# A change to a kernel

A Trainium2 kernel in Tile. Each change is traced through the code before it is run; then its result is given, and at the end why.

## The inputs

From the reference program:

~~~python
D_MODEL = 1024
BATCH = 1
SEQ = 1024
DEPTH = 1
D_MIX = D_MODEL
ATT_WIDTH = D_MIX // 2
POOL_WIDTH = D_MIX - ATT_WIDTH
HEAD_DIM = 64
N_HEADS = ATT_WIDTH // HEAD_DIM
IDX_HEADS = 4
IDX_DIM = 64
IDX_ROPE_DIM = 32
INDEX_TOPK = 256
POOL_WINDOWS = (2, 4, 8, 16)
N_POOL_GROUPS = len(POOL_WINDOWS)
POOL_CH = POOL_WIDTH // N_POOL_GROUPS
D_FF = 2816
ROPE_THETA = 10000.0
NORM_EPS = 1e-6
Q_BLOCK = 128
IN_SPLITS = (ATT_WIDTH, ATT_WIDTH, ATT_WIDTH, IDX_HEADS * IDX_DIM, IDX_DIM, IDX_HEADS, POOL_WIDTH)
IN_COLS = sum(IN_SPLITS)
kernel_name = "hybrid_dsa_multiscale_pool_macaron"
_drawn_inputs = setup_inputs
def setup_inputs(seed: int = 0) -> dict:
    key = jax.random.key(seed)
    ks = jax.random.split(key, 20)
    f32 = jnp.float32
    def nrm(k, shape, fan_in):
        return jax.random.normal(k, shape, f32) * fan_in ** -0.5
    def gain(k, shape):
        return 1.0 + 0.02 * jax.random.normal(k, shape, f32)
    L = DEPTH
    return {
        "x": jax.random.normal(ks[0], (BATCH, SEQ, D_MODEL), f32),
        "ffn1_norm": gain(ks[1], (L, D_MODEL)),
        "ffn1_w_gate": nrm(ks[2], (L, D_MODEL, D_FF), D_MODEL),
        "ffn1_w_up": nrm(ks[3], (L, D_MODEL, D_FF), D_MODEL),
        "ffn1_w_down": nrm(ks[4], (L, D_FF, D_MODEL), D_FF),
        "mix_norm": gain(ks[5], (L, D_MODEL)),
        "w_in": nrm(ks[6], (L, D_MODEL, IN_COLS), D_MODEL),
        "q_norm": gain(ks[7], (L, HEAD_DIM)),
        "k_norm": gain(ks[8], (L, HEAD_DIM)),
        "pool_w": nrm(ks[9], (L, N_POOL_GROUPS, POOL_CH, POOL_CH), POOL_CH),
        "pool_scale": 0.5 + 0.05 * jax.random.normal(ks[10], (L, POOL_WIDTH), f32),
        "w_out": nrm(ks[11], (L, D_MIX, D_MODEL), D_MIX),
        "ffn2_norm": gain(ks[12], (L, D_MODEL)),
        "ffn2_w_gate": nrm(ks[13], (L, D_MODEL, D_FF), D_MODEL),
        "ffn2_w_up": nrm(ks[14], (L, D_MODEL, D_FF), D_MODEL),
        "ffn2_w_down": nrm(ks[15], (L, D_FF, D_MODEL), D_FF),
    }
def setup_inputs(seed=0):
    import zlib
    import numpy as np
    out = dict(_drawn_inputs(seed))
    spreads = {}
    factors = {'ffn1_norm': 5.196, 'mix_norm': 5.07, 'q_norm': 8.0, 'k_norm': 8.0, 'ffn2_norm': 7.59}
    for name, (base, spread) in spreads.items():
        noise = np.random.default_rng([zlib.crc32(name.encode()), seed]).standard_normal(out[name].shape)
        drawn = base * np.exp(spread * noise) if base else spread * noise
        out[name] = __import__('jax').numpy.asarray(drawn.astype(out[name].dtype))
    for name, factor in factors.items():
        out[name] = (out[name] * factor).astype(out[name].dtype)
    return out
~~~

## The kernel

This version passes the check below. Parts that the changes do not touch are left out, as marked.

~~~python
from contextlib import ExitStack, nullcontext
import numpy as np
import concourse.bass as bass
import concourse.tile as tile
from concourse import mybir
from concourse.masks import make_identity
from concourse._compat import with_exitstack
F32 = mybir.dt.float32
F32R = mybir.dt.float32r
BF16 = mybir.dt.bfloat16
I32 = mybir.dt.int32
AF = mybir.ActivationFunctionType
ALU = mybir.AluOpType
AX = mybir.AxisListType
S = 1024
D = 1024
DFF = 2816
HALF = 512
NK = D // 128
NF = DFF // 128
NH = 8
HD = 64
NEG = -1e30
DIAG = -1e38
TOPK = 256
EPS = 1e-6
C_Q, C_K, C_V, C_I, C_U = 0, 512, 1024, 1536, 1860
N_I = 324
HIGH = 10_000_000
NPIECE = 56
@with_exitstack
def hybrid_layer(ctx: ExitStack, tc: tile.TileContext, x, ffn1_norm, ffn1_w_gate, ffn1_w_up,
# ... lines 33 to 35 left out
    sb = ctx.enter_context(tc.tile_pool(name="sb", bufs=1))
    pp = ctx.enter_context(tc.tile_pool(name="pp", bufs=1, space=bass.MemoryType.PSUM))
    dr = ctx.enter_context(tc.tile_pool(name="dr", bufs=1, space=bass.MemoryType.DRAM))
    BUFS = {"XA": 4, "XB": 4, "x8": 4, "w": 5, "qm": 2, "a": 4, "bw": 3, "R": 4, "sc": 4, "mk": 6, "t": 2,
            "st": 4, "sel": 1, "sm": 3, "st2": 1}
    PBUFS = {"fg": 3, "pv": 1, "ba": 2, "bt": 2}
    uid = [0]
    def t(tag, shape, dt=F32, role=None):
        uid[0] += 1
        return sb.tile(shape, dt, name=f"{role or tag}{uid[0]}", tag=tag, bufs=BUFS.get(tag, 1))
    def bank(tag, role=None):
        uid[0] += 1
        return pp.tile([128, 512], F32, name=f"{role or tag}{uid[0]}", tag=tag, bufs=PBUFS[tag])
    def f(ap):
        return ap.bitcast(F32)
    last_pe = [None]
    last_sp = [None]
    last_raw = [None]
    def mm(o, lhs, rhs, start, stop, goes_on=False):
        last_pe[0] = nc.tensor.matmul(o, lhs, rhs, start=start, stop=stop, skip_group_check=goes_on).ins
    def turn(o, src):
        last_pe[0] = nc.tensor.transpose(o, src, ident).ins
    def mm3(o, lh, ll, rh, rl, start, stop):
        mm(o, lh, rh, start, False)
        mm(o, lh, rl, False, False)
        mm(o, ll, rh, False, stop)
    ident = sb.tile([128, 128], F32, name="ident")
    make_identity(nc, ident)
    diag = sb.tile([128, 128], F32, name="diag")
    gains = sb.tile([128, 3, NK], F32, name="gains")
    pscale = sb.tile([128, 4], F32, name="pscale")
    gqk = sb.tile([128, 2, 2, HD], F32, name="gqk")
    ki = sb.tile([128, S], F32R, name="ki")
    wi = sb.tile([128, 8, 4], F32, name="wi")
    halo = sb.tile([128, 4, 16], F32, name="halo")
    mhalf = sb.tile([128, 8], F32, name="mhalf")
    nc.vector.memset(mhalf, -0.5)
    nc.vector.memset(halo, 0.0)
    q_dr = [dr.tile([4, 2, 128, 2, 256], F32, name=f"q_dr{h}") for h in range(2)]
    qi_dr = [[dr.tile([4, HD, 2, 128], F32, name=f"qi_dr{h}_{i}") for i in range(4)] for h in range(2)]
    k_dr = dr.tile([4, 128, 2, S], F32, name="k_dr")
    v_dr = dr.tile([S, NH, 2, HD], F32, name="v_dr")
    m_dr = [dr.tile([NK, 128, 2, HALF], F32, name=f"m_dr{h}") for h in range(2)]
    x_dr = [dr.tile([HALF, D], F32, name=f"x_dr{h}") for h in range(2)]
    a_dr = dr.tile([NF, 128, S], F32, name="a_dr")
    p_dr = [dr.tile([128, 2, 512], F32, name=f"p_dr{i}") for i in range(NPIECE)]
    xs = [None, None]
    def new_x(h):
        xs[h] = [t("x8", [128, 2, D]) for _ in range(2)]
    def x_at(h, i):
        return xs[h][i // 2][:, i % 2]
    def load_x(h, n=2):
        new_x(h)
        for i in range(0, 4, n):
            r0 = h * HALF + i * 128
            nc.sync.dma_start(xs[h][i // 2][:, i % 2:i % 2 + n],
                              x[0, r0:r0 + n * 128].rearrange("(i p) c -> p i c", p=128))
    def park_x(h):
        for i in range(2):
            nc.sync.dma_start(x_dr[h][i * 256:(i + 1) * 256].rearrange("(i p) c -> p i c", p=128), xs[h][i])
    def fetch_x(h):
        new_x(h)
        for i in range(2):
            nc.sync.dma_start(xs[h][i], x_dr[h][i * 256:(i + 1) * 256].rearrange("(i p) c -> p i c", p=128))
    def bcast(ap, n):
        return bass.AP(tensor=ap.tensor, offset=ap.offset, ap=[[0, 128], [1, n]])
    def load_gains():
        for i, g in enumerate((ffn1_norm, mix_norm, ffn2_norm)):
            nc.sync.dma_start(gains[:, i], g[0].rearrange("(k p) -> p k", p=128))
    def load_consts():
        nc.sync.dma_start(diag, c_diag)
        nc.sync.dma_start(pscale, pool_scale[0].rearrange("(g p) -> p g", p=128))
        for i, g in enumerate((q_norm, k_norm)):
            nc.sync.dma_start(gqk[:, i, 0], bcast(g, HD))
            nc.sync.dma_start(gqk[:, i, 1, :32], bcast(g[0, 32:], 32))
            nc.sync.dma_start(gqk[:, i, 1, 32:], bcast(g[0, :32], 32))
    def rstd_of(ss, n, width):
        r = t("st", [128, 8])
        nc.gpsimd.tensor_scalar(r[:, :n], ss, 1.0 / width, EPS, op0=ALU.mult, op1=ALU.add)
        nc.gpsimd.tensor_tensor(r[:, :n], r[:, :n], mhalf[:, :n], op=ALU.pow)
        return r
    def normed(h, i, tag="sc"):
        xi = t(tag, [128, D])
        junk = t("mk", [128, D], BF16)
        ss = t("st", [128, 8])
        nc.scalar.activation(junk, x_at(h, i), AF.Square, accum_out=ss[:, :1])
        r = rstd_of(ss[:, :1], 1, D)
        nc.vector.tensor_scalar(xi, x_at(h, i), r[:, :1], None, op0=ALU.mult)
        return xi
    def normed_in_place(h, i):
        xi = x_at(h, i)
        junk = t("mk", [128, D], BF16)
        ss = t("st", [128, 8])
        nc.scalar.activation(junk, xi, AF.Square, accum_out=ss[:, :1])
        r = rstd_of(ss[:, :1], 1, D)
        nc.vector.tensor_scalar(xi, xi, r[:, :1], None, op0=ALU.mult)
        return xi
    def norm_transposed(h, which, region, home="sc", tags=("ba", "bt")):
        hT = [t("X" + region, [128, 4, HALF], F32R) for j in range(4)]
        xn = []
        for i in range(4):
            xn.append(normed(h, i, home))
            yield 2.5
        for k in range(NK):
            ps = bank(tags[k % 2])
            for i in range(4):
                turn(ps[:, i * 128:(i + 1) * 128], xn[i][:, k * 128:(k + 1) * 128])
            hi, lo = hT[k // 4][:, k % 4], hT[2 + k // 4][:, k % 4]
            g = gains[:, which, k:k + 1]
            nc.scalar.activation(hi, ps, AF.Copy, scale=g)
            nc.vector.scalar_tensor_tensor(lo, ps, g, f(hi), op0=ALU.mult, op1=ALU.subtract)
            yield 0.8
        return [hT[k // 4][:, k % 4] for k in range(NK)], [hT[2 + k // 4][:, k % 4] for k in range(NK)]
    def split(hi, lo, src, eng):
        nc.scalar.copy(hi, src)
        eng.tensor_sub(lo, src, f(hi))
    def rows(ap, n0, n1, c0, c1):
        return ap[0, n0 * 128:n1 * 128, c0:c1].rearrange("(k p) c -> p k c", p=128)
    def mixer_pieces():
        for which in range(3):
            for k in range(NK):
                yield rows(w_in, k, k + 1, (C_Q, C_K, C_V)[which], (C_Q, C_K, C_V)[which] + 512)
        for k in range(NK):
            yield rows(w_in, k, k + 1, C_I, C_I + N_I)
        for g in range(4):
            for kk in range(2):
                yield rows(w_in, 4 * kk, 4 * kk + 4, C_U + g * 128, C_U + (g + 1) * 128)
        for k in range(NK):
            for c in range(2):
                yield rows(w_out, k, k + 1, c * 512, (c + 1) * 512)
    P_QKV, P_I, P_U, P_O = 0, 24, 32, 40
    pieces = enumerate(mixer_pieces())
    def make_piece():
        i, src = next(pieces, (None, None))
        if src is None:
            return
        a, b = src.shape[1:]
        raw = t("mk", [128, 512], role="praw")
        nc.sync.dma_start(raw[:, :a * b].rearrange("p (a b) -> p a b", a=a), src)
        part = [t("mk", [128, 512], F32R, "p") for _ in range(2)]
        with tc.high_priority(offset=HIGH):
            split(part[0][:, :a * b], part[1][:, :a * b], raw[:, :a * b], nc.gpsimd)
        for l in range(2):
            nc.sync.dma_start(p_dr[i][:, l, :a * b], f(part[l][:, :a * b]))
    def get_piece(i, n=512):
        w = t("bw", [128, 2, 512], F32R)
        last_sp[0] = nc.sync.dma_start(f(w[:, :, :n]), p_dr[i][:, :, :n]).ins
        return w[:, :, :n]
    def norm_blocks(which):
        small = iter(["R"] * 4 + ["bw"] * 3 + ["a"] * 4 + ["sc"])
        def operand(p):
            if p in "1267":
                x = t("XA" if p in "12" else "XB", [128, 4, HALF], F32R, "B")
                return [x[:, k] for k in range(4)]
            x = [t(next(small), [128, 2, HALF], F32R, "B") for _ in range(2)]
            return [x[k // 2][:, k % 2] for k in range(4)]
        B = {p: (operand(p), operand(p)) for p in "1267543"}
        def turned(h, k):
            ps = bank("bt" if k % 2 else "ba")
            for i in range(4):
                turn(ps[:, i * 128:(i + 1) * 128], xn[i][:, k * 128:(k + 1) * 128])
            return ps, gains[:, which, k:k + 1]
        xn = [normed_in_place(0, i) for i in range(4)]
        for k in range(NK):
            ps, g = turned(0, k)
            hi, lo = (b[k % 4] for b in B["12"[k // 4]])
            nc.scalar.activation(hi, ps, AF.Copy, scale=g)
            nc.vector.scalar_tensor_tensor(lo, ps, g, f(hi), op0=ALU.mult, op1=ALU.subtract)
        yield B
        xn = [normed_in_place(1, i) for i in range(4)]
        b22, t1 = ([t(tag, [128, 2, 512], role=role) for _ in range(2)] for tag, role in (("qm", "b22"), ("w", "t1")))
        b22, t1 = ([x[k // 2][:, k % 2] for k in range(4)] for x in (b22, t1))
        t3 = []
        for k in range(4):
            ps, g = turned(1, 4 + k)
            nc.scalar.activation(b22[k], ps, AF.Copy, scale=g)
            ps, g = turned(1, k)
            nc.vector.scalar_tensor_tensor(t1[k], ps, g, f(B["1"][0][k]), op0=ALU.mult, op1=ALU.subtract)
            t3.append(t("mk", [128, 512], role="t3"))
            nc.vector.scalar_tensor_tensor(t3[k], ps, g, b22[k], op0=ALU.mult, op1=ALU.subtract)
            nc.gpsimd.tensor_sub(t1[k], t1[k], f(B["1"][1][k]))
        for k in range(4):
            split(B["5"][0][k], B["5"][1][k], t1[k], nc.vector)
        for k in range(4):
            split(B["7"][0][k], B["7"][1][k], t3[k], nc.vector)
        yield
        for k in range(4):
            nc.gpsimd.tensor_sub(t1[k], b22[k], t1[k])
            split(B["6"][0][k], B["6"][1][k], t1[k], nc.vector)
        for k in range(4):
            split(B["3"][0][k], B["3"][1][k], b22[k], nc.vector)
        for k in range(4):
            nc.vector.tensor_sub(b22[k], f(B["2"][0][k]), t1[k])
            nc.gpsimd.tensor_add(b22[k], b22[k], f(B["2"][1][k]))
            split(B["4"][0][k], B["4"][1][k], b22[k], nc.vector)
        yield
    def first_blocks(W, tags):
        out = {}
        for p, k in (("1", 0), ("2", 4)):
            raw = t("t", [128, 4, 128], role="raw0")
            nc.sync.dma_start(raw, rows(W, k, k + 4, 0, 128))
            out[p] = t(tags[k // 4], [128, 2, 4, 128], F32R, "w0")
            with tc.high_priority(offset=HIGH):
                split(out[p][:, 0], out[p][:, 1], raw, nc.vector)
        return out
    def quad(W, j, which="1675243"):
        raw = t("x8", [128, NK, 256])
        for k in range(0, NK, 4):
# ... lines 244 to 257 left out
        return out
    def product(o, w, b, first):
        for k in range(4):
            mm(o, w[:, 0, k], b[0][k], first and k == 0, False, not first)
            mm(o, w[:, 0, k], b[1][k], False, False, not first)
            mm(o, w[:, 1, k], b[0][k], False, k == 3, not first)
# ... lines 264 to 273 left out
        home = {"1": 0, "2": 0, "6": 1, "7": 2, "4": 2, "5": 3, "3": 3}
        done = set()
        def finish(c, src):
            if gate:
                nc.scalar.activation(g[c], src, AF.Silu)
            else:
                nc.vector.scalar_tensor_tensor(g[c], src, 0.5, g[c], op0=ALU.mult, op1=ALU.mult)
                ff, col = 2 * j + int(c[0]) - 1, (int(c[1]) - 1) * HALF
                nc.sync.dma_start(a_out[ff, :, col:col + HALF], g[c])
        def c22():
            nc.vector.tensor_add(u3, u3, b[3])
            finish("22", u3)
        def add21():
            nc.vector.tensor_add(c21, u2, b[2])
            finish("21", c21)
        def add12():
            nc.vector.tensor_add(u2, u2, b[3])
            finish("12", u2)
# ... lines 292 to 311 left out
    def expand(which, wg, wu, a_out, each=None):
        state = {}
        load_x(0, 1)
        load_gains()
        early = [first_blocks(wg, ("w", "w")), first_blocks(wu, ("w", "sc"))]
        load_x(1, 1)
        stages = norm_blocks(which)
        B = next(stages)
        nxt = None
        for j in range(NF // 2):
            steps = [None, None]
            if j == 0:
                for n in range(2):
                    steps[n] = blocks(n == 0, 0, state, a_out)
                    steps[n]("1", early[n], B)
                    steps[n]("2", early[n], B)
                next(stages)
                nxt = quad(wg, 0, "57634")
                next(stages)
            for up in range(2):
                w = nxt
                step = steps[up] or blocks(not up, j, state, a_out)
                order = "57634" if j == 0 else "1675243"
                for n, p in enumerate(order):
                    if n == len(order) - 1:
                        if not up:
                            nxt = quad(wu, j, "57634" if j == 0 else "1675243")
                        elif j + 1 < NF // 2:
                            nxt = quad(wg, j + 1)
                    step(p, w, B)
            if each is not None:
                for _ in range(6):
                    each()
    GROUPS = [range(k, min(k + 4, NF)) for k in range(0, NF, 4)]
    subs = [(nc.vector,)]
    nsplit = [0]
    def split_shared(hi, lo, src):
        nsplit[0] += 1
        with tc.high_priority(offset=HIGH):
            split(hi, lo, src, subs[0][nsplit[0] % len(subs[0])])
# ... lines 352 to 361 left out
    def down_group(h, gr, acts, wd, scale, done=None):
        n = len(gr)
        for c in range(2):
            cols = slice(c * 512, (c + 1) * 512)
            wts = down_weights(wd, gr, c)
            for i in range(4):
# ... lines 368 to 380 left out
                yield 0.68 * n
    def down(h, a_in, wd):
        for gr in GROUPS:
            n = len(gr)
            raw = t("XB", [128, 4, 512], role="rawa")
            nc.sync.dma_start(raw[:, :n], a_in[gr[0]:gr[0] + n, :, h * HALF:(h + 1) * HALF].rearrange("k p c -> p k c"))
            acts = []
            for j in range(n):
                a = t("a", [128, 2, 512], F32R)
                split_shared(a[:, 0], a[:, 1], raw[:, j])
                acts.append(a)
            yield from down_group(h, gr, acts, wd, 1.0)
    def ffn(h, hT, wg, wu, wd, done):
        hi, lo = hT
        def expand2(ff, W):
            wts = []
            for k0 in range(0, NK, 4):
                raw = t("R", [128, 4, 256], role="rawe")
                last_raw[0] = nc.sync.dma_start(raw, rows(W, k0, k0 + 4, ff * 128, (ff + 2) * 128)).ins
                wts.append(raw)
            for e in range(2):
                ps = bank("fg")
                for k0 in range(0, NK, 4):
                    w = t("w", [128, 2, 4, 128], F32R)
                    split_shared(w[:, 0], w[:, 1], wts[k0 // 4][:, :, e * 128:(e + 1) * 128])
                    for k in range(4):
                        mm3(ps, w[:, 0, k], w[:, 1, k], hi[k0 + k], lo[k0 + k], k0 + k == 0, k0 + k == NK - 1)
                yield ps
        pend = None
        for gr in GROUPS:
            acts = []
            for ff in range(gr[0], gr[-1] + 1, 2):
                s2 = []
                for pg in expand2(ff, wg):
                    s = t("t", [128, 512], role="silu")
                    with tc.high_priority(offset=HIGH):
                        nc.scalar.activation(s, pg, AF.Silu)
                    s2.append(s)
                    yield 5.4
                if pend is not None:
                    yield from down_group(*pend)
                    pend = None
                for s, pu in zip(s2, expand2(ff, wu)):
                    a = t("a", [128, 2, 512], F32R)
                    with tc.high_priority(offset=HIGH):
                        nc.vector.tensor_mul(s, s, pu)
                        nc.scalar.copy(a[:, 0], s)
                        subs[0][-1].tensor_sub(a[:, 1], s, f(a[:, 0]))
                    acts.append(a)
                    yield 5.4
            pend = (h, gr, acts, wd, 0.5, done)
        yield from down_group(*pend)
    def out_proj(h, region, last):
        mt = {}
        for k in (4, 5, 6, 7, 0, 1, 2):
            if k % 2 == 0:
                pair = t("X" + region, [128, 2, 2, HALF], F32R)
                n = 1 if k == 2 else 2
                nc.gpsimd.dma_start(pair[:, :n].rearrange("p k l c -> p k (l c)"),
                                    m_dr[h][k:k + n].rearrange("k p l c -> p k (l c)"))
            mt[k] = [pair[:, k % 2, l] for l in range(2)]
        mt[3] = last
        for c in range(2):
            banks = [bank(tag, "op") for tag in ("ba", "ba", "bt", "bt")]
            for n, k in enumerate((4, 5, 6, 7, 0, 1, 2, 3)):
                with tc.issue_after(last_raw[0]) if c == 0 and n >= 3 else nullcontext():
                    wt = get_piece(P_O + 2 * k + c)
                hi, lo = mt[k]
                for i in range(4):
                    tok = slice(i * 128, (i + 1) * 128)
                    mm3(banks[i], hi[:, tok], lo[:, tok], wt[:, 0], wt[:, 1], n == 0, n == NK - 1)
                if c == 0 and n == 5:
                    with tc.issue_after(last_sp[0]):
                        fetch_x(h)
                yield 0.0
            for i in range(4):
                xo = x_at(h, i)[:, c * 512:(c + 1) * 512]
                nc.vector.tensor_add(xo, banks[i], xo)
            yield 1.0
    def proj(hT, first, n, rounds=(("ba", "ba", "bt", "bt"),)):
        hi, lo = hT
        banks = []
        for tags in rounds:
            some = [bank(tag, "pj") for tag in tags]
            for k in range(NK):
                wt = get_piece(first + k, n)
                for i, b in enumerate(some, len(banks)):
                    tok = slice(i * 128, (i + 1) * 128)
                    mm3(b[:, :n], hi[k][:, tok], lo[k][:, tok], wt[:, 0], wt[:, 1], k == 0, k == NK - 1)
            banks += some
        return banks
    def rope_tables(h):
        cs = t("mk", [128, 4, 2, HD])
        nc.sync.dma_start(cs, c_rope[h])
        return cs
    def index_proj(h, hT, cs):
        banks = proj(hT, P_I, N_I)
        for i in range(4):
            g = 4 * h + i
            s = t("sc", [128, D])
            nc.scalar.copy(s[:, 512:512 + N_I], banks[i][:, :N_I])
            r = s[:, 512:832].rearrange("p (h d) -> p h d", d=HD)
            o = s[:, 0:320].rearrange("p (h d) -> p h d", d=HD)
            m = t("mk", [128, 512])[:, :160].rearrange("p (h d) -> p h d", d=32)
            sh = [128, 5, 2, 16]
            cv = cs[:, i, 0].rearrange("p (a b two) -> p a b two", a=2, two=2)[:, :, :, 0]
            cv = cv[:, None].to_broadcast(sh)
            ns = cs[:, i, 1].rearrange("p (a b two) -> p a b two", a=2, two=2)[:, :, :, 0]
            nc.vector.tensor_mul(o[:, :, 0:32].rearrange("p h (a b) -> p h a b", a=2),
                                 r[:, :, 0:32].rearrange("p h (a b) -> p h a b", a=2), cv)
            nc.vector.tensor_mul(m[:, :, 0:16], r[:, :, 16:32], ns[:, 0:1].to_broadcast([128, 5, 16]))
            nc.vector.tensor_mul(m[:, :, 16:32], r[:, :, 0:16], ns[:, 1:2].to_broadcast([128, 5, 16]))
            nc.vector.tensor_add(o[:, :, 0:32], o[:, :, 0:32], m)
            nc.scalar.copy(o[:, :, 32:64], r[:, :, 32:64])
            nc.scalar.copy(s[:, 320:384], s[:, 256:320])
            nc.scalar.mul(wi[:, g], s[:, 832:836], 2.0 ** -4)
            ps = bank("pv", "it")
            for j in range(3):
                turn(ps[:, j * 128:(j + 1) * 128], s[:, j * 128:(j + 1) * 128])
            q2 = t("mk", [128, 2, 2, 128], F32R)
            pq = ps[:, :256].rearrange("p (a c) -> p a c", a=2)
            nc.scalar.copy(q2[:, :, 0], pq)
            nc.vector.tensor_sub(q2[:, :, 1], pq, f(q2[:, :, 0]))
            nc.sync.dma_start(qi_dr[h][i].rearrange("(a h) d l c -> (h d) a (l c)", a=2),
                              f(q2).rearrange("p a l c -> p a (l c)"))
            k2, pk = ki[:, g * 128:(g + 1) * 128], ps[:, 256:384]
            nc.scalar.copy(k2, pk)
            nc.vector.tensor_sub(k2[64:], pk[64:], f(k2[64:]))
            yield 3.0
    def qk_proj(h, hT, cs, which):
        banks = proj(hT, P_QKV + 8 * which, 512)
        for i in range(4):
            s = t("sc", [128, D], role="qk")
            tab = t("st2", [128, 2, HD])
            nc.gpsimd.tensor_mul(tab, gqk[:, which], cs[:, i])
            n = s[:, 512:].rearrange("p (h d) -> p h d", d=HD)
            o = s[:, :512].rearrange("p (h d) -> p h d", d=HD)
            with tc.high_priority(offset=HIGH):
                nc.scalar.copy(s[:, 512:], banks[i])
            nc.scalar.activation(s[:, :512], s[:, 512:], AF.Square)
            ss = t("st", [128, 8])
            nc.vector.reduce_sum(ss, o, axis=AX.X)
            r = rstd_of(ss, 8, HD)
            nc.vector.tensor_mul(n, n, r[:, :, None].to_broadcast([128, NH, HD]))
            m = t("mk", [128, 512], role="qm").rearrange("p (h d) -> p h d", d=HD)
            nc.vector.tensor_mul(o, n, tab[:, 0:1].to_broadcast([128, NH, HD]))
            nc.gpsimd.tensor_mul(m[:, :, 0:32], n[:, :, 32:64], tab[:, 1:2, 0:32].to_broadcast([128, NH, 32]))
            nc.gpsimd.tensor_mul(m[:, :, 32:64], n[:, :, 0:32], tab[:, 1:2, 32:64].to_broadcast([128, NH, 32]))
            nc.vector.tensor_add(o, o, m)
            pt = bank("pv", "qt")
            for p in range(4):
                turn(pt[:, p * 128:(p + 1) * 128], s[:, p * 128:(p + 1) * 128])
            hi, lo = t("mk", [128, 512], F32R), t("mk", [128, 512], F32R)
            nc.scalar.copy(hi, pt)
            nc.vector.tensor_sub(lo, pt, f(hi))
            for l, v in enumerate((hi, lo)):
                if which:
                    dst = k_dr[:, :, l, h * HALF + i * 128:h * HALF + (i + 1) * 128]
                else:
                    dst = q_dr[h][:, i // 2, :, l, i % 2 * 128:(i % 2 + 1) * 128]
                nc.sync.dma_start(dst.rearrange("a p c -> p a c"), f(v).rearrange("p (a c) -> p a c", a=4))
            yield 0.0
    def v_proj(h, hT):
        banks = proj(hT, P_QKV + 16, 512)
        for i in range(4):
            hi, lo = t("mk", [128, 512], F32R), t("mk", [128, 512], F32R)
            nc.scalar.copy(hi, banks[i])
            nc.vector.tensor_sub(lo, banks[i], f(hi))
            for l, v in enumerate((hi, lo)):
                nc.sync.dma_start(v_dr[h * HALF + i * 128:h * HALF + (i + 1) * 128, :, l], f(v).rearrange("p (h d) -> p h d", d=HD))
            yield 0.0
    def pool_mixer(h, hT):
        hi, lo = hT
        tiles = []
        for g in range(4):
            ps = bank("bt", "pu")
            for kk in range(2):
                wt = get_piece(P_U + 2 * g + kk).rearrange("p l (a b) -> p l a b", a=4)
                for k in range(4):
                    mm3(ps, wt[:, 0, k], wt[:, 1, k], hi[4 * kk + k], lo[4 * kk + k],
                        kk == 0 and k == 0, kk == 1 and k == 3)
            pwt = t("mk", [128, 144])
            pw, count = pwt[:, :128], pwt[:, 128:]
            nc.sync.dma_start(pw, pool_w[0, g])
            nc.sync.dma_start(count, bcast(c_count[0, g * 16:], 16))
            po = bank("pv", "po")
            ut = t("sc", [128, D])
            nc.scalar.copy(ut[:, 16:528], ps)
            nc.scalar.copy(ut[:, 0:16], halo[:, g])
            nc.scalar.copy(halo[:, g], ut[:, 512:528])
            win = 2 << g
            for c in range(2):
                u = ut[:, 256 * c:256 * c + 272]
                bufs = [ut[:, 528:800], t("mk", [128, 512])[:, :272]]
                cur, w, b = u, 1, 0
                while w < win:
                    nxt = bufs[b]
                    nc.gpsimd.tensor_add(nxt[:, 2 * w - 1:], cur[:, 2 * w - 1:], cur[:, w - 1:272 - w])
                    cur, w, b = nxt, 2 * w, 1 - b
                o = bufs[b]
                if h == 0 and c == 0:
                    nc.vector.tensor_mul(cur[:, 16:32], cur[:, 16:32], count)
                    nc.vector.scalar_tensor_tensor(o[:, 32:], cur[:, 32:], 1.0 / win, u[:, 32:],
                                                   op0=ALU.mult, op1=ALU.subtract)
                    nc.vector.tensor_sub(o[:, 16:32], cur[:, 16:32], u[:, 16:32])
                else:
                    nc.vector.scalar_tensor_tensor(o[:, 16:], cur[:, 16:], 1.0 / win, u[:, 16:],
                                                   op0=ALU.mult, op1=ALU.subtract)
                mm(po[:, 256 * c:256 * c + 256], pw, o[:, 16:], True, True)
            m = t("sc", [128, 2, 512], F32R)
            nc.scalar.activation(m[:, 0], po, AF.Copy, scale=pscale[:, g:g + 1])
            nc.vector.scalar_tensor_tensor(m[:, 1], po, pscale[:, g:g + 1], f(m[:, 0]),
                                           op0=ALU.mult, op1=ALU.subtract)
            nc.sync.dma_start(m_dr[h][4 + g], f(m))
            yield 0.0
    def scores(h, i, sc):
        g = 4 * h + i
        n2 = (g // 2 + 1) * 256
        qi = t("qm", [128, 4, 256], F32R)
        for l in range(2):
            nc.gpsimd.dma_start(qi[l * 64:(l + 1) * 64], qi_dr[h][i].rearrange("h d l c -> d h (l c)"))
        for c0 in range(0, n2, 512):
            cw = min(512, n2 - c0)
            o = sc[:, c0:c0 + cw]
            for hd in range(4):
                b = bank("ba")
                for l in range(2):
                    mm(b[:, :cw], qi[:, hd, l * 128:(l + 1) * 128], ki[:, c0:c0 + cw], l == 0, l == 1)
                w = wi[:, g, hd:hd + 1]
                if hd == 0:
                    nc.vector.tensor_scalar(o, b[:, :cw], 0.0, w, op0=ALU.max, op1=ALU.mult)
                else:
                    r = t("mk", [128, 512])
                    nc.scalar.activation(r[:, :cw], b[:, :cw], AF.Relu)
                    nc.vector.scalar_tensor_tensor(o, r[:, :cw], w, o, op0=ALU.mult, op1=ALU.add)
                yield 0.55
        d = sc[:, g * 128:(g + 1) * 128]
        nc.vector.scalar_tensor_tensor(d, diag, DIAG, d, op0=ALU.mult, op1=ALU.add)
    def top_masks(h, tiles, sc, masks):
        m = len(tiles)
        ns = [(4 * h + i + 1) * 128 for i in tiles]
        d = m // 2
        dve, act = slice(0, d), slice(d, m)
        st = t("sel", [128, 8, 4], I32)
        c, cx, taken = (st[:, i, :m] for i in range(3))
        cnt, th, t1, mag, goal = (f(st[:, i, :m]) for i in range(3, 8))
        def count(j, op, thr):
            nc.vector.tensor_scalar(masks[j][:, :ns[j]], sc[j][:, :ns[j]], thr, None, op0=op, op1=ALU.add,
                                    accum_out=cnt[:, j:j + 1])
        def counted(op, thr):
            for j in range(m):
                count(j, op, thr[:, j:j + 1])
        for j in range(m):
            count(j, ALU.is_ge, 0.0)
            nc.vector.memset(goal[:, j:j + 1], float(TOPK) if j < d else float(2 * TOPK - ns[j]))
        nc.vector.tensor_scalar(taken, cnt, float(TOPK), None, op0=ALU.is_ge)
        nc.vector.memset(c[:, dve], -1)
        nc.vector.memset(cx[:, dve], 0)
        nc.vector.memset(c[:, act], 0x7FFFFFFF)
        nc.vector.memset(cx[:, act], -0x80000000)
        nc.vector.copy_predicated(c, taken, cx)
        nc.vector.tensor_scalar(c, c, 1 << 30, None, op0=ALU.bitwise_xor)
        for bit in range(30, -1, -1):
            for j in range(d, m):
                nc.scalar.activation(masks[j][:, :ns[j]], sc[j][:, :ns[j]], AF.Sign, bias=f(c[:, j:j + 1]),
                                     accum_out=cnt[:, j:j + 1])
            if bit:
                nc.vector.tensor_scalar(cx, c, 1 << (bit - 1), None, op0=ALU.bitwise_xor)
            for j in range(d):
                count(j, ALU.is_ge, f(c[:, j:j + 1]))
            nc.vector.tensor_tensor(taken, cnt, goal, op=ALU.is_lt)
            nc.vector.scalar_tensor_tensor(c, taken, bit, cx if bit else c, op0=ALU.logical_shift_left,
                                           op1=ALU.bitwise_xor)
            yield 0.0
        nc.vector.tensor_scalar(th[:, act], f(c[:, act]), -1.0, None, op0=ALU.mult)
        nc.vector.tensor_copy(th[:, dve], f(c[:, dve]))
        nc.vector.tensor_scalar(t1, th, -1.0, None, op0=ALU.mult)
        nc.vector.tensor_max(mag, th, t1)
        nc.vector.scalar_tensor_tensor(t1, mag, 0.625 * 2.0 ** -23, th, op0=ALU.mult, op1=ALU.add)
        counted(ALU.is_ge, t1)
        nc.vector.tensor_scalar(taken, cnt, float(TOPK), None, op0=ALU.is_ge)
        nc.vector.copy_predicated(th, taken, t1)
        nc.vector.scalar_tensor_tensor(th, mag, 2.0 ** -126, th, op0=ALU.is_ge, op1=ALU.mult)
        counted(ALU.is_gt, th)
        nc.vector.tensor_scalar(cnt, cnt, -2.0, 2.0 * TOPK, op0=ALU.mult, op1=ALU.add)
        for j in range(m):
            n, n2 = ns[j], (ns[j] + 255) // 256 * 256
            e, k, s = t("mk", [128, S], BF16)[:, :n], masks[j][:, :n], sc[j][:, :n]
            nc.vector.tensor_scalar(e, s, th[:, j:j + 1], None, op0=ALU.is_equal)
            nc.vector.tensor_tensor_scan(s, e, e, 0.0, op0=ALU.add, op1=ALU.add)
            nc.vector.scalar_tensor_tensor(e, s, cnt[:, j:j + 1], e, op0=ALU.is_le, op1=ALU.mult)
            nc.vector.tensor_add(k, k, e)
            nc.vector.tensor_scalar(k, k, 0.0, NEG, op0=ALU.is_equal, op1=ALU.mult)
            if n2 > n:
                nc.gpsimd.memset(masks[j][:, n:n2], NEG)
            yield 0.0
    def causal_mask(i, m):
        if i:
            nc.gpsimd.memset(m[:, :128], 0.0)
        else:
            nc.gpsimd.memset(m[:, 128:256], NEG)
        nc.vector.tensor_scalar(m[:, i * 128:(i + 1) * 128], diag, NEG, None, op0=ALU.mult)
    def attention(h, masks, region):
        n_k = (h + 1) * HALF
        def load_kv(hp):
# ... lines 686 to 693 left out
        def load_q(hp, ql):
            qt = t("qm", [128, 2, 512], F32R)
            src = q_dr[h][hp, ql].rearrange("(a d) l c -> d a (l c)", a=2)
            for l in range(2):
                nc.gpsimd.dma_start(qt[l * 64:(l + 1) * 64], src)
            return qt.rearrange("p a (l c) -> p a l c", l=2)
# ... lines 700 to 722 left out
        slot = [0]
# ... lines 724 to 746 left out
        for hp in range(4):
            ks, vt = load_kv(hp)
            mo = t("mk", [128, HALF], role="o")
            for ql in range(2):
                nk = 512 * h + 256 * ql + 256
                qt = load_q(hp, ql)
                for hd in range(2):
# ... lines 754 to 757 left out
                    last = ql == 1 and hd == 1
                    def pend(hd=hd, ql=ql, nk=nk, sm=sm, vt=vt, mo=mo, hp=hp, last=last):
                        values(hd, ql, nk, sm, vt, mo)
                        if last:
                            parts = [t("mk", [128, HALF], F32R, "mo") for _ in range(2)]
                            split(parts[0], parts[1], mo, nc.gpsimd)
                            if hp == 3:
                                return parts
                            for l in range(2):
                                nc.sync.dma_start(m_dr[h][hp, :, l], f(parts[l]))
        last = pend()
        yield 14.0 if h else 4.0
        return last
    def both(a, b, ratio, want):
        due = 0.0
        for _ in a:
            yield want
            due += ratio
            while due >= 1.0:
                due -= 1.0
                w = next(b, None)
                if w is not None:
                    yield w
        yield from b
    def chain(*parts):
        for p in parts:
            yield from p
    strict = [False]
    LAG = 2
    def fill(main, other):
        due, marks = 0.0, []
        while True:
            try:
                due += next(main)
            except StopIteration as e:
                return e.value
            marks.append(last_pe[0])
            mark = marks[max(0, len(marks) - 1 - LAG)]
            while due > 0.0:
                with tc.issue_after(mark) if strict[0] else nullcontext():
                    got = next(other, None)
                due = 0.0 if got is None else due - got
    def rest(other):
        for _ in other:
            pass
    def mixer(h, region):
        hT = yield from norm_transposed(h, 1, region)
        park_x(h)
        cs = rope_tables(h)
        yield from index_proj(h, hT, cs)
        masks = t("x8", [128, 4, S], BF16)
        masks = [masks[:, i] for i in range(4)]
        todo = [i for i in range(4) if 4 * h + i >= 2]
        sc = {}
        for n, i in enumerate(todo):
            if h and n < 2:
                sc[i] = t("sc", [128, S])
            else:
                if n % 2 == 0:
                    two = t("x8" if h else "XB", [128, 2, S])
                sc[i] = two[:, n % 2]
        for i in todo:
            yield from scores(h, i, sc[i])
        for i in range(4):
            if i not in todo:
                causal_mask(i, masks[i])
        yield from both(chain(pool_mixer(h, hT), qk_proj(h, hT, cs, 1), qk_proj(h, hT, cs, 0), v_proj(h, hT)),
                        top_masks(h, todo, [sc[i] for i in todo], [masks[i] for i in todo]), *((2.2, 10.0) if h else (3.5, 3.0)))
        strict[0] = True
        last = yield from attention(h, masks, region)
        yield from out_proj(h, region, last)
    expand(0, ffn1_w_gate, ffn1_w_up, a_dr, make_piece)
    load_x(0)
    load_x(1)
    load_consts()
    rest(down(0, a_dr, ffn1_w_down))
    other = down(1, a_dr, ffn1_w_down)
    fill(mixer(0, "A"), other)
    hT0 = fill(norm_transposed(0, 2, "A"), other)
    strict[0] = False
    w2 = (ffn2_w_gate, ffn2_w_up, ffn2_w_down)
    rest(other)
    other = ffn(0, hT0, *w2, out)
    fill(mixer(1, "B"), other)
    hT1 = fill(norm_transposed(1, 2, "B"), other)
    rest(other)
    rest(ffn(1, hT1, *w2, out))
def _consts():
    pos = np.arange(S, dtype=np.float32)
    inv = np.float32(10000.0) ** (-np.arange(32, dtype=np.float32) / np.float32(32))
    ang = (pos[:, None] * inv[None, :].astype(np.float32)).astype(np.float32)
    c, s = np.cos(ang).astype(np.float32), np.sin(ang).astype(np.float32)
    tab = np.stack([np.concatenate([c, c], 1), np.concatenate([-s, s], 1)], 1)
    rope = np.ascontiguousarray(tab.reshape(2, 4, 128, 2, HD).transpose(0, 2, 1, 3, 4))
    diag = np.triu(np.ones((128, 128), np.float32), 1)
    cnt = np.stack([1.0 / np.minimum(np.arange(16) + 1, 2 << g) for g in range(4)]).astype(np.float32)
    return {"rope": rope, "diag": diag, "count": cnt.reshape(1, 64)}
_INS = ["x", "ffn1_norm", "ffn1_w_gate", "ffn1_w_up", "ffn1_w_down", "mix_norm", "w_in", "q_norm", "k_norm",
        "pool_w", "pool_scale", "w_out", "ffn2_norm", "ffn2_w_gate", "ffn2_w_up", "ffn2_w_down"]
_OUTS = [((1, 1024, 1024), "float32")]
def kernel(**inputs):
    import concourse.bacc as bacc
    from concourse.bass_utils import run_bass_kernel_spmd
    nc = bacc.Bacc("TRN2", target_bir_lowering=False, num_devices=1)
    arrays, args = {}, []
    given = {n: np.ascontiguousarray(inputs[n]) for n in _INS}
    given.update(_consts())
    for n, a in given.items():
        arrays[f"in_{n}_dram"] = a
        args.append(nc.dram_tensor(f"in_{n}_dram", a.shape, mybir.dt.from_np(a.dtype), kind="ExternalInput").ap())
    for i, (shape, dtype) in enumerate(_OUTS):
        args.append(nc.dram_tensor(f"out_{i}_dram", shape, mybir.dt.from_np(np.dtype(dtype)),
                                   kind="ExternalOutput").ap())
    with tile.TileContext(nc, schedule_with_timeline_sim=True) as tc:
        hybrid_layer(tc, *args)
    r = run_bass_kernel_spmd(nc, [arrays], core_ids=[0])
    return r.results[0]["out_0_dram"]
~~~

## The check

Each version is built for the chip and then run in the instruction-level simulator with its race detector on. The run must end, and the outputs must be finite and agree with the reference within bounds. A version can fail by a data race, a semaphore race, a deadlock, NaN or inf, wrong values, a read of memory that it has not written, or a refusal by the build. The simulator fills memory that was never written with NaN and refuses most reads of bytes that still belong to an earlier tile. Tile gives a tile its slot at its first write; tiles of one tag take their slots in the order in which the code first writes them, while other ready work may be reordered; a deadlock over slots is found when the kernel is built.

## Change 1, to the kernel above

~~~diff
--- before.py
+++ after.py
@@ -122,6 +122,8 @@
         r = rstd_of(ss[:, :1], 1, D)
         nc.vector.tensor_scalar(xi, x_at(h, i), r[:, :1], None, op0=ALU.mult)
         return xi
+    def wanted(own, want):
+        return want
     def normed_in_place(h, i):
         xi = x_at(h, i)
         junk = t("mk", [128, D], BF16)
@@ -130,12 +132,12 @@
         r = rstd_of(ss[:, :1], 1, D)
         nc.vector.tensor_scalar(xi, xi, r[:, :1], None, op0=ALU.mult)
         return xi
-    def norm_transposed(h, which, region, home="sc", tags=("ba", "bt")):
+    def norm_transposed(h, which, region, home="sc", tags=("ba", "bt"), says=wanted):
         hT = [t("X" + region, [128, 4, HALF], F32R) for j in range(4)]
         xn = []
         for i in range(4):
             xn.append(normed(h, i, home))
-            yield 2.5
+            yield says(0.0, 2.5)
         for k in range(NK):
             ps = bank(tags[k % 2])
             for i in range(4):
@@ -144,7 +146,7 @@
             g = gains[:, which, k:k + 1]
             nc.scalar.activation(hi, ps, AF.Copy, scale=g)
             nc.vector.scalar_tensor_tensor(lo, ps, g, f(hi), op0=ALU.mult, op1=ALU.subtract)
-            yield 0.8
+            yield says(0.45, 0.8)
         return [hT[k // 4][:, k % 4] for k in range(NK)], [hT[2 + k // 4][:, k % 4] for k in range(NK)]
     def split(hi, lo, src, eng):
         nc.scalar.copy(hi, src)
@@ -177,8 +179,8 @@
             split(part[0][:, :a * b], part[1][:, :a * b], raw[:, :a * b], nc.gpsimd)
         for l in range(2):
             nc.sync.dma_start(p_dr[i][:, l, :a * b], f(part[l][:, :a * b]))
-    def get_piece(i, n=512):
-        w = t("bw", [128, 2, 512], F32R)
+    def get_piece(i, n=512, tag="bw"):
+        w = t(tag, [128, 2, 512], F32R, "bw")
         last_sp[0] = nc.sync.dma_start(f(w[:, :, :n]), p_dr[i][:, :, :n]).ins
         return w[:, :, :n]
     def norm_blocks(which):
@@ -444,7 +446,7 @@
             banks = [bank(tag, "op") for tag in ("ba", "ba", "bt", "bt")]
             for n, k in enumerate((4, 5, 6, 7, 0, 1, 2, 3)):
                 with tc.issue_after(last_raw[0]) if c == 0 and n >= 3 else nullcontext():
-                    wt = get_piece(P_O + 2 * k + c)
+                    wt = get_piece(P_O + 2 * k + c, tag="bw" if h else "sc")
                 hi, lo = mt[k]
                 for i in range(4):
                     tok = slice(i * 128, (i + 1) * 128)
@@ -457,27 +459,25 @@
                 xo = x_at(h, i)[:, c * 512:(c + 1) * 512]
                 nc.vector.tensor_add(xo, banks[i], xo)
             yield 1.0
-    def proj(hT, first, n, rounds=(("ba", "ba", "bt", "bt"),)):
+    def proj(hT, first, n, says, want, tags=("ba", "ba", "bt", "bt")):
         hi, lo = hT
-        banks = []
-        for tags in rounds:
-            some = [bank(tag, "pj") for tag in tags]
-            for k in range(NK):
-                wt = get_piece(first + k, n)
-                for i, b in enumerate(some, len(banks)):
-                    tok = slice(i * 128, (i + 1) * 128)
-                    mm3(b[:, :n], hi[k][:, tok], lo[k][:, tok], wt[:, 0], wt[:, 1], k == 0, k == NK - 1)
-            banks += some
+        banks = [bank(tag, "pj") for tag in tags]
+        for k in range(NK):
+            wt = get_piece(first + k, n)
+            for i, b in enumerate(banks):
+                tok = slice(i * 128, (i + 1) * 128)
+                mm3(b[:, :n], hi[k][:, tok], lo[k][:, tok], wt[:, 0], wt[:, 1], k == 0, k == NK - 1)
+            yield says(12 * n * 0.00045, want)
         return banks
     def rope_tables(h):
         cs = t("mk", [128, 4, 2, HD])
         nc.sync.dma_start(cs, c_rope[h])
         return cs
-    def index_proj(h, hT, cs):
-        banks = proj(hT, P_I, N_I)
+    def index_proj(h, hT, cs, says, home, tags):
+        banks = yield from proj(hT, P_I, N_I, says, 0.0, tags)
         for i in range(4):
             g = 4 * h + i
-            s = t("sc", [128, D])
+            s = t(home, [128, D], role="ix")
             nc.scalar.copy(s[:, 512:512 + N_I], banks[i][:, :N_I])
             r = s[:, 512:832].rearrange("p (h d) -> p h d", d=HD)
             o = s[:, 0:320].rearrange("p (h d) -> p h d", d=HD)
@@ -506,11 +506,16 @@
             k2, pk = ki[:, g * 128:(g + 1) * 128], ps[:, 256:384]
             nc.scalar.copy(k2, pk)
             nc.vector.tensor_sub(k2[64:], pk[64:], f(k2[64:]))
-            yield 3.0
-    def qk_proj(h, hT, cs, which):
-        banks = proj(hT, P_QKV + 8 * which, 512)
+            yield says(0.4, 3.0)
+    def parts_of(h):
+        if h:
+            both = t("a", [128, 2, 512], F32R, "parts")
+            return both[:, 0], both[:, 1]
+        return t("mk", [128, 512], F32R), t("mk", [128, 512], F32R)
+    def qk_proj(h, hT, cs, which, says, want, home, tags):
+        banks = yield from proj(hT, P_QKV + 8 * which, 512, says, want, tags)
         for i in range(4):
-            s = t("sc", [128, D], role="qk")
+            s = t(home, [128, D], role="qk")
             tab = t("st2", [128, 2, HD])
             nc.gpsimd.tensor_mul(tab, gqk[:, which], cs[:, i])
             n = s[:, 512:].rearrange("p (h d) -> p h d", d=HD)
@@ -530,7 +535,7 @@
             pt = bank("pv", "qt")
             for p in range(4):
                 turn(pt[:, p * 128:(p + 1) * 128], s[:, p * 128:(p + 1) * 128])
-            hi, lo = t("mk", [128, 512], F32R), t("mk", [128, 512], F32R)
+            hi, lo = parts_of(h)
             nc.scalar.copy(hi, pt)
             nc.vector.tensor_sub(lo, pt, f(hi))
             for l, v in enumerate((hi, lo)):
@@ -539,21 +544,21 @@
                 else:
                     dst = q_dr[h][:, i // 2, :, l, i % 2 * 128:(i % 2 + 1) * 128]
                 nc.sync.dma_start(dst.rearrange("a p c -> p a c"), f(v).rearrange("p (a c) -> p a c", a=4))
-            yield 0.0
-    def v_proj(h, hT):
-        banks = proj(hT, P_QKV + 16, 512)
+            yield says(0.45, want)
+    def v_proj(h, hT, says, want, tags):
+        banks = yield from proj(hT, P_QKV + 16, 512, says, want, tags)
         for i in range(4):
-            hi, lo = t("mk", [128, 512], F32R), t("mk", [128, 512], F32R)
+            hi, lo = parts_of(h)
             nc.scalar.copy(hi, banks[i])
             nc.vector.tensor_sub(lo, banks[i], f(hi))
             for l, v in enumerate((hi, lo)):
                 nc.sync.dma_start(v_dr[h * HALF + i * 128:h * HALF + (i + 1) * 128, :, l], f(v).rearrange("p (h d) -> p h d", d=HD))
-            yield 0.0
-    def pool_mixer(h, hT):
+            yield says(0.0, want)
+    def pool_mixer(h, hT, says, want, home, tag):
         hi, lo = hT
         tiles = []
         for g in range(4):
-            ps = bank("bt", "pu")
+            ps = bank(tag, "pu")
             for kk in range(2):
                 wt = get_piece(P_U + 2 * g + kk).rearrange("p l (a b) -> p l a b", a=4)
                 for k in range(4):
@@ -564,7 +569,7 @@
             nc.sync.dma_start(pw, pool_w[0, g])
             nc.sync.dma_start(count, bcast(c_count[0, g * 16:], 16))
             po = bank("pv", "po")
-            ut = t("sc", [128, D])
+            ut = t(home, [128, D], role="ut")
             nc.scalar.copy(ut[:, 16:528], ps)
             nc.scalar.copy(ut[:, 0:16], halo[:, g])
             nc.scalar.copy(halo[:, g], ut[:, 512:528])
@@ -587,12 +592,12 @@
                     nc.vector.scalar_tensor_tensor(o[:, 16:], cur[:, 16:], 1.0 / win, u[:, 16:],
                                                    op0=ALU.mult, op1=ALU.subtract)
                 mm(po[:, 256 * c:256 * c + 256], pw, o[:, 16:], True, True)
-            m = t("sc", [128, 2, 512], F32R)
+            m = t(home, [128, 2, 512], F32R, "pm")
             nc.scalar.activation(m[:, 0], po, AF.Copy, scale=pscale[:, g:g + 1])
             nc.vector.scalar_tensor_tensor(m[:, 1], po, pscale[:, g:g + 1], f(m[:, 0]),
                                            op0=ALU.mult, op1=ALU.subtract)
             nc.sync.dma_start(m_dr[h][4 + g], f(m))
-            yield 0.0
+            yield says(6.5, want)
     def scores(h, i, sc):
         g = 4 * h + i
         n2 = (g // 2 + 1) * 256
@@ -800,47 +805,90 @@
     def rest(other):
         for _ in other:
             pass
-    def mixer(h, region):
-        hT = yield from norm_transposed(h, 1, region)
-        park_x(h)
-        cs = rope_tables(h)
-        yield from index_proj(h, hT, cs)
-        masks = t("x8", [128, 4, S], BF16)
-        masks = [masks[:, i] for i in range(4)]
-        todo = [i for i in range(4) if 4 * h + i >= 2]
-        sc = {}
-        for n, i in enumerate(todo):
-            if h and n < 2:
-                sc[i] = t("sc", [128, S])
-            else:
-                if n % 2 == 0:
-                    two = t("x8" if h else "XB", [128, 2, S])
-                sc[i] = two[:, n % 2]
+    behind = [None]
+    MINE = ("ba", "ba", "bt", "bt")
+    BESIDE = ("fg", "fg", "fg", "bt")
+    def projections(h, hT, cs, says, want, homes, tags):
+        yield from pool_mixer(h, hT, says, want, homes[0], tags[3])
+        yield from qk_proj(h, hT, cs, 1, says, want, homes[1], tags)
+        yield from qk_proj(h, hT, cs, 0, says, want, homes[1], tags)
+        yield from v_proj(h, hT, says, want, tags)
+        if h:
+            behind[0] = last_pe[0]
+    def new_masks():
+        masks = t("x8", [128, 4, S], BF16, "masks")
+        return [masks[:, i] for i in range(4)]
+    def search(h, masks, todo, sc):
+        return top_masks(h, todo, [sc[i] for i in todo], [masks[i] for i in todo])
+    def first_mixer():
+        hT = yield from norm_transposed(0, 1, "A")
+        park_x(0)
+        cs = rope_tables(0)
+        yield from index_proj(0, hT, cs, wanted, "sc", MINE)
+        masks = new_masks()
+        two = t("XB", [128, 2, S])
+        sc = {2: two[:, 0], 3: two[:, 1]}
+        for i in (2, 3):
+            yield from scores(0, i, sc[i])
+        for i in range(2):
+            causal_mask(i, masks[i])
+        yield from both(projections(0, hT, cs, wanted, 0.0, ("sc", "sc"), MINE), search(0, masks, [2, 3], sc),
+                        1.3, 2.5)
+        strict[0] = True
+        last = yield from attention(0, masks, "A")
+        yield from out_proj(0, "A", last)
+    def after(mark, steps):
+        while True:
+            with tc.issue_after(mark):
+                got = next(steps, None)
+            if got is None:
+                return
+            yield got
+    filling = [True]
+    def either(own, want):
+        return own if filling[0] else want
+    def second_mixer_opens():
+        hT = yield from norm_transposed(1, 1, "B", "a", ("fg", "fg"), either)
+        park_x(1)
+        cs = rope_tables(1)
+        yield from index_proj(1, hT, cs, either, "a", BESIDE)
+        yield from projections(1, hT, cs, either, 2.7, ("w", "R"), BESIDE)
+    def second_mixer():
+        masks = new_masks()
+        todo = list(range(4))
+        sc = {0: t("sc", [128, S]), 1: t("sc", [128, S])}
+        two = t("x8", [128, 2, S])
+        sc.update({2: two[:, 0], 3: two[:, 1]})
         for i in todo:
-            yield from scores(h, i, sc[i])
-        for i in range(4):
-            if i not in todo:
-                causal_mask(i, masks[i])
-        yield from both(chain(pool_mixer(h, hT), qk_proj(h, hT, cs, 1), qk_proj(h, hT, cs, 0), v_proj(h, hT)),
-                        top_masks(h, todo, [sc[i] for i in todo], [masks[i] for i in todo]), *((2.2, 10.0) if h else (3.5, 3.0)))
+            yield from scores(1, i, sc[i])
+        for _ in search(1, masks, todo, sc):
+            yield 3.4
         strict[0] = True
-        last = yield from attention(h, masks, region)
-        yield from out_proj(h, region, last)
+        last = yield from attention(1, masks, "B")
+        yield from out_proj(1, "B", last)
     expand(0, ffn1_w_gate, ffn1_w_up, a_dr, make_piece)
     load_x(0)
     load_x(1)
     load_consts()
     rest(down(0, a_dr, ffn1_w_down))
-    other = down(1, a_dr, ffn1_w_down)
-    fill(mixer(0, "A"), other)
+    opening = second_mixer_opens()
+    other = chain(down(1, a_dr, ffn1_w_down), opening)
+    fill(first_mixer(), other)
     hT0 = fill(norm_transposed(0, 2, "A"), other)
     strict[0] = False
     w2 = (ffn2_w_gate, ffn2_w_up, ffn2_w_down)
-    rest(other)
-    other = ffn(0, hT0, *w2, out)
-    fill(mixer(1, "B"), other)
-    hT1 = fill(norm_transposed(1, 2, "B"), other)
-    rest(other)
+    filling[0] = False
+    for _ in range(8 * 3 + 4 * 3 + 40):
+        if behind[0] is not None:
+            break
+        next(other, None)
+    filling[0] = False
+    step2 = after(behind[0], ffn(0, hT0, *w2, out))
+    fill(other, step2)
+    fill(second_mixer(), step2)
+    hT1 = fill(norm_transposed(1, 2, "B"), step2)
+    strict[0] = False
+    rest(step2)
     rest(ffn(1, hT1, *w2, out))
 def _consts():
     pos = np.arange(S, dtype=np.float32)
~~~

### Trace

1. Hunks in order.
- `wanted`: a chooser of yield values.
- `norm_transposed` gets `says`; it touches XA/XB, `home` and the banks named by `tags`.
- `get_piece` gets a tag (bw or sc, 4 KiB each).
- `out_proj`: pieces come from sc for h=0; banks stay ba, ba, bt, bt.
- `proj` becomes a generator that yields after every k, so its four banks stay held across yields.
- `index_proj`, `qk_proj` and `pool_mixer` take homes and bank tags, `v_proj` bank tags; `parts_of` uses tag a for h=1.
- `mixer` is split into `first_mixer`, `second_mixer_opens` and `second_mixer`. The opening runs after `down(1)` as filler beside `first_mixer`.
- The driver adds a loop of 76 trips and `after(behind[0], ...)`.

2. `norm_transposed` and x8. Could the opening read `xs[1]` before it is complete? `other = chain(down(1, ...), opening)` emits all of `down(1)` first, and the generator body runs lazily. For x8, the printed lines of `first_mixer` hold masks plus xs[1]; `fetch_x(0)` can take slots freed by old xs[0][1], by masks or by `park_x(1)`. Later, xs[0], the second masks and `two` make four. This closes.

3. Homes. `normed(1, i, "a")` is [128,1024] fp32, 4096 B, equal to a's [128,2,512]. ut in w and qk in R are 4096 B as well. Four xn fit in four a slots, since the acts of `down(1)` are all emitted earlier. sc in `out_proj(0)` has four slots, and the index, qk and ut tiles there are dead by then. No growth.

4. Halo. `pool_mixer(1)` must follow `pool_mixer(0)`. The filler `down(1)` costs 0.68·22·8 = 119.7. Main has yielded 4·2.5 + 8·0.8 = 16.4, then 12 for the index steps, 8·0.55 = 4.4 for scores, total 32.8; pool 0 adds four times 2.5, giving 42.8. So pool 0 is emitted long before the opening starts. The `projections(0)` steps number 4+12+12+12 = 40, so main reaches 132.8 at their end, and the opening starts at about k=35 (32.8 + 87.5 = 120.3).

5. XB at that point. `two` in XB is read by `search`; 33 search steps at 1.3 per step end by about step 26, before step 35. The opening's four XB tiles can be had.

6. bt at the start of the opening. The first `index_proj(1)` step appears near k=37, while `v_proj(0)` still holds its two bt banks with evacuations at k=39 and 40. The new bt matmul waits for an ACT copy and a DVE subtract that need no later PE work; `strict[0]` is still False. That wait resolves.

7. mk, six slots. cs(1) lives across yields, mo across a head pair, and the last `parts` pair through `out_proj(0)`. A pool step adds pwt and one or two work tiles: 2+1+1+1 = 5, at most 6. The printed lines fit; attention is left out in part.

8. `proj` held across yields, now against `out_proj(0)`. `BESIDE = ("fg", "fg", "fg", "bt")`: from its first step until its fourth evacuation step, an opening projection owns one of the two bt slots. `out_proj(0)` does `banks = [bank(tag, "op") for tag in ("ba", "ba", "bt", "bt")]` and writes all four at n=0. Is the opening inside such a window when `out_proj(0)` begins?

9. Opening costs with `filling[0]` True. Norm 8·0.45 = 3.6. Index 8·1.75 + 4·0.4 = 15.6, to 19.2. Pool 4·6.5 = 26, to 45.2, no bank held between steps. K: 8·2.765 + 1.8 = 23.9, to 69.1. Q to 93. V to 115. bt is thus held nearly all the time from about 3.6 to 19, and from about 45 to 115.

10. The budget at `out_proj(0)` is 132.8 − 119.7 = 13.1 plus attention's yields for h=0. The loop body of attention is partly left out. Only its last yield is printed: `yield 14.0 if h else 4.0`. There are 4·2·2 = 16 head steps. If each yields that much, they sum to 64 and before the last yield the opening stands near 77, three pieces into the Q projection, bt held. Any attention sum from roughly 35 to 100 puts the opening in a bt window; a sum of roughly 7 to 30 would put it in the pool stage, where nothing is held.

11. Following the held case. `banks[3]` of `out_proj(0)` needs the second bt slot at its n=0 matmul. That slot is freed only when the opening's `nc.scalar.copy(s[:, 512:], banks[i])` for i=3 has run, which needs the opening's remaining k matmuls. During c=0 every out_proj yield is 0.0, so `while due > 0.0` takes no opening step. The next opening steps come after `yield 1.0`, or in the following norm fill.

12. Could those later matmuls be moved ahead of the waiting one? `strict[0] = True` was set before attention, so each is issued under `tc.issue_after(mark)`. With LAG 2 the mark after c=0 is the last matmul of a late n step, a write to `banks[3]` itself. In the norm fill the first marks are again out_proj's last matmul, since `normed` issues no PE work. So: opening matmul after out_proj matmul (the edge), out_proj matmul after bt release (the slot), bt release after opening matmul (the data). A cycle with no schedule out of it.

13. Does anything else empty the opening first? The 76-trip loop that drains it stands after `fill(first_mixer(), other)` and after the norm fill, so it is too late. The 64 opening steps do fit in 76, so `behind[0]` would be set and `issue_after(None)` is not met. The following `fill(other, step2)` then finds an exhausted generator.

14. DRAM. `qk_proj(1)` writes k_dr columns 512 and up beside attention(0), whose `n_k` is 512; `v_proj(1)` writes v_dr rows 512 and up. Tile tracks these tiles; any coarse dependence points backward in program order. ki columns 512 and up are not read by attention in the printed lines. `behind` then orders ffn's matmuls after the opening, which frees fg before `expand2`.

15. Weighing. Values, shapes and spaces close on the printed lines. The fault is slot contention on bt between the opening's held projection bank and `out_proj(0)`, closed into a cycle by the strict edges. Its one uncertain term is the unseen sum of attention's yields, and the likely value of about 64 lies well inside the bad range. The forecast is a deadlock over slots, found when the kernel is built.

Verdict before the run: it deadlocks (chance of passing: 27 in 100).

### Result

The version deadlocked.

~~~text
DeadlockException: Deadlock detected!
Tile st21404_8459 (needed by I-8460, InstTensorTensor from kernel.py::520) is waiting for a slot of tag 'st2' of pool 'sb' (bufs=1); all of that tag's slots are held by st21397_8433.
Tile qm1536_9126 (needed by I-9127, InstDMACopy from kernel.py::606) is waiting for a slot of tag 'qm' of pool 'sb' (bufs=2); all of that tag's slots are held by qm1496_8960, qm1517_9045.
Tile bw1428_8540 (needed by I-8541, InstDMACopy from kernel.py::184) is waiting for a slot of tag 'bw' of pool 'sb' (bufs=3); all of that tag's slots are held by bw1365_8242, bw1386_8388, bw1391_8410.
Tile bw1359_8178 (needed by I-8179, InstDMACopy from kernel.py::184) is waiting for a slot of tag 'sc' of pool 'sb' (bufs=4); all of that tag's slots are held by bw1355_8122, bw1356_8136, bw1357_8150, bw1358_8164.
Tile op1354_8121 (needed by I-8133, InstMatmult from kernel.py::55) is waiting for a slot of tag 'bt' of pool 'pp' (bufs=2); all of that tag's slots are held by op1353_8120, pj1313_7903.
If the tiles on a line above must be live at the same time, raise bufs= for their tag or give some of them another tag.
  line 919, in kernel: with tile.TileContext(nc, schedule_with_timeline_sim=True) as tc:
~~~

## Trying a fix

Steps 8, 11 and 12 found this fault: op1354, needed by I-8133, waits because op1353 and the opening's pj1313 hold both bt slots. A repair can leave that held bank out of `out_proj(0)`'s demand. The pv bank suits: its earlier printed users evacuate within one step.

~~~diff
--- before.py
+++ after.py
@@ -444,5 +444,5 @@
         mt[3] = last
         for c in range(2):
-            banks = [bank(tag, "op") for tag in ("ba", "ba", "bt", "bt")]
+            banks = [bank(tag, "op") for tag in ("ba", "ba", "bt", "bt" if h else "pv")]
             for n, k in enumerate((4, 5, 6, 7, 0, 1, 2, 3)):
                 with tc.issue_after(last_raw[0]) if c == 0 and n >= 3 else nullcontext():
~~~

One opening bt plus one `out_proj(0)` bt fit two slots, and PSUM stays at eight banks. Each column pass reads its pv bank before `yield 1.0` lets the opening advance, so releases on both sides come earlier in the code. The printed norm that follows needs one bt at a time. Attention's left-out pv use likely ends in `pend()`. A hidden fault in the second mixer or the drain remains the main risk, and a moderate one. Chance of passing: 74 in 100.

The patched version passed the check.

The run confirms that moving the fourth bank for h=0 from `bt` to `pv` removes the reported deadlock and that no second fault fails the check; the patched version was not run on a chip. The forecast's word on attention's `pv` use rests on left-out lines. The patch removes the third claim on `bt`, and so cures the fault. Finishing the open projection before `out_proj(0)` is another place to mend; that was not run.

## Why change 1 failed

The deciding rule follows from the code and the slot message: a tag with two slots cannot serve a group that needs both while a third holder's release is ordered behind that group. In the first kernel `proj` emitted all its matmuls in one step, and the filler beside `mixer(0)` was `down`, which ran no projections.

On a chip. The build stops while the instructions are being ordered, so no program exists and nothing reaches a chip.

The trace in hindsight. Steps 8, 11 and 12 decided it, and they hold.

Step 4's figures stand: in `both(a, b, ratio, want)` with 1.3 and 2.5, each of the 40 projection steps yields 2.5 and each search step passes on its own 0.0, so 100 is added to 32.8.

Step 10's attention sum of 64 was a guess on left-out lines; the message shows that a bank was held, but does not give that sum. The patched version leaves those yields as they were and passes, so it does not give the sum either.

To carry over. When a generator yields while it holds tiles, such as PSUM banks in accumulation, and runs as filler under ordering edges to the main stream, count for each tag whether the main stream can take all the slots it needs at once while the filler holds its own.
